# A change to a kernel

A Trainium2 kernel in raw Bass. Each change is traced through the code before it is run; then its result is given, and at the end why.

## The inputs

From the reference program:

~~~python
D_MODEL = 1024
BATCH = 1
SEQ = 256
DEPTH = 1
FOURIER_GROUPS = 4
FOURIER_CH = 128
FOURIER_WIDTH = FOURIER_GROUPS * FOURIER_CH
HEAD_DIM = 64
N_Q_HEADS = 8
N_KV_HEADS = 2
GQA_GROUP = N_Q_HEADS // N_KV_HEADS
ATTN_WIDTH = N_Q_HEADS * HEAD_DIM
KV_WIDTH = N_KV_HEADS * HEAD_DIM
MIX_WIDTH = FOURIER_WIDTH + ATTN_WIDTH
IN_WIDTH = FOURIER_WIDTH + ATTN_WIDTH + 2 * KV_WIDTH
WINDOW = 128
Q_BLOCK = 128
N_BUCKETS = 32
MAX_DISTANCE = 128
N_EXPERTS = 32
TOP_K = 4
D_EXPERT = D_MODEL
SWIGLU_ALPHA = 1.702
SWIGLU_LIMIT = 7.0
EXPERT_BLOCK = 256
NORM_EPS = 1e-5
QK_EPS = 1e-6
kernel_name = "hybrid_fnet_swa_moe_encoder"
_drawn_inputs = setup_inputs
def setup_inputs(seed: int = 0) -> dict:
    key = jax.random.key(seed)
    ks = jax.random.split(key, 20)
    f32 = jnp.float32
    nrm = lambda k, shape, scale: jax.random.normal(k, shape, f32) * scale
    return {
        "x": nrm(ks[0], (BATCH, SEQ, D_MODEL), 1.0),
        "norm1": 1.0 + nrm(ks[1], (DEPTH, D_MODEL), 0.02),
        "w_in": nrm(ks[2], (DEPTH, D_MODEL, IN_WIDTH), D_MODEL ** -0.5),
        "q_norm": 1.0 + nrm(ks[3], (DEPTH, HEAD_DIM), 0.02),
        "k_norm": 1.0 + nrm(ks[4], (DEPTH, HEAD_DIM), 0.02),
        "sinks": nrm(ks[5], (DEPTH, N_Q_HEADS), 0.5),
        "rel_bias": nrm(ks[6], (N_BUCKETS, N_Q_HEADS), 0.3),
        "w_fourier": nrm(ks[7], (DEPTH, FOURIER_GROUPS, FOURIER_CH, FOURIER_CH), FOURIER_CH ** -0.5),
        "g_fourier_out": 1.0 + nrm(ks[8], (DEPTH, FOURIER_WIDTH), 0.02),
        "g_attn_out": 1.0 + nrm(ks[9], (DEPTH, ATTN_WIDTH), 0.02),
        "w_out": nrm(ks[10], (DEPTH, MIX_WIDTH, D_MODEL), MIX_WIDTH ** -0.5),
        "norm2": 1.0 + nrm(ks[11], (DEPTH, D_MODEL), 0.02),
        "w_router": nrm(ks[12], (DEPTH, D_MODEL, N_EXPERTS), D_MODEL ** -0.5),
        "b_router": nrm(ks[13], (DEPTH, N_EXPERTS), 0.01),
        "w_gate_up": nrm(ks[14], (DEPTH, N_EXPERTS, D_MODEL, 2 * D_EXPERT), D_MODEL ** -0.5),
        "b_gate_up": nrm(ks[15], (DEPTH, N_EXPERTS, 2 * D_EXPERT), 0.01),
        "w_down": nrm(ks[16], (DEPTH, N_EXPERTS, D_EXPERT, D_MODEL), D_EXPERT ** -0.5),
        "b_down": nrm(ks[17], (DEPTH, N_EXPERTS, D_MODEL), 0.01),
    }
def setup_inputs(seed=0):
    import zlib
    import numpy as np
    out = dict(_drawn_inputs(seed))
    spreads = {}
    factors = {'k_norm': 2.71, 'sinks': 8.0, 'b_gate_up': 8.0, 'b_down': 8.0}
    for name, (base, spread) in spreads.items():
        noise = np.random.default_rng([zlib.crc32(name.encode()), seed]).standard_normal(out[name].shape)
        drawn = base * np.exp(spread * noise) if base else spread * noise
        out[name] = __import__('jax').numpy.asarray(drawn.astype(out[name].dtype))
    for name, factor in factors.items():
        out[name] = (out[name] * factor).astype(out[name].dtype)
    return out
~~~

## The kernel

This version passes the check below. Parts that the changes do not touch are left out, as marked.

~~~python
from contextlib import ExitStack
import concourse.bass as bass
import numpy as np
from concourse import mybir
F32 = mybir.dt.float32
F32R = mybir.dt.float32r
I32 = mybir.dt.int32
ALU = mybir.AluOpType
ACT = mybir.ActivationFunctionType
AX_X = mybir.AxisListType.X
P = 128
SEQ, D = 256, 1024
NT = SEQ // P
KD = D // P
G, FC = 4, 128
FW = G * FC
# ... lines 17 to 20 left out
NB, MAXD, WINDOW = 32, 128, 128
E, TOPK, DE = 32, 4, 1024
SLOTS = 64
PASSES = SEQ // SLOTS
NORM_EPS, QK_EPS = 1e-5, 1e-6
LIMIT, ALPHA = 7.0, 1.702
MASKED = -1e30
TILE = 512
GU_TILES, DN_TILES = 2 * DE // TILE, D // TILE
TILES = GU_TILES + DN_TILES
# ... lines 31 to 45 stand in the diff
def constants():
    c = np.zeros((P, NCONST), np.float32)
    def put(name, a):
        lo, hi = CONST[name]
        c[:a.shape[0], lo:hi] = a
    put("ident", np.eye(P))
    pos, ch = np.arange(SEQ), np.arange(FC)
    ang = 2 * np.pi * ((pos[:, None] * pos[None]) % SEQ) / SEQ
    rows = lambda a: a.reshape(NT, P, SEQ).transpose(1, 0, 2).reshape(P, NT * SEQ)
    put("cos_pos", rows(np.cos(ang)))
    put("msin_pos", rows(-np.sin(ang)))
    angc = 2 * np.pi * ((ch[:, None] * ch[None]) % FC) / FC
    ortho = 1.0 / np.sqrt(SEQ * FC)
    put("cos_ch", np.cos(angc) * ortho)
    put("sin_ch", np.sin(angc) * ortho)
# ... lines 61 to 63 left out
    half, exact = NB // 2, NB // 4
    m = np.zeros((NB + 1, EXT))
    for i in range(EXT):
# ... lines 67 to 72 left out
        while large < half - 1 and n * n >= exact * exact * 2 ** (large + 1 - exact):
            large += 1
        m[(half if rel > 0 else 0) + (n if n < exact else large), i] = 1
    put("bucket", m)
    put("iota", np.tile(np.arange(SLOTS), 2)[None].repeat(P, 0))
    put("fold", np.concatenate([np.eye(SLOTS)] * 2))
    return c
def hybrid_layer(nc, x, norm1, w_in, q_norm, k_norm, sinks, rel_bias, w_fourier, g_fourier_out, g_attn_out,
                 w_out, norm2, w_router, b_router, w_gate_up, b_gate_up, w_down, b_down, consts, bias_rows, out):
    base = -(-nc.sbuf_base // 64) * 64
# ... lines 83 to 94 stand in the diff
    k_t = sb("k_t", [SEQ], F32, 132)
    u_t = sb("u_t", [G, SEQ], F32, 133)
    ch_w = sb("ch_w", [G, 2, FC], F32, 137)
    w_f_sb = sb("w_f_sb", [G, FC], F32, 141)
# ... lines 99 to 110 stand in the diff
    pq = sb("pq", [NT, 2, FW], F32, 168)
    toep = sb("toep", [HQ, TOEP], F32, 176)
    mix_t = sb("mix_t", [KD, SEQ], F32, 168)
    norm2_sb = sb("norm2_sb", [D], F32, 184)
# ... lines 115 to 139 stand in the diff
    scrap = sb("scrap", [D], F32, 188)
    def c(name, rows=P):
        lo, hi = CONST[name]
        return const[0:rows, lo:hi]
    ident = c("ident")
    _n = [0]
    def cells(n):
        _n[0] += n
        assert _n[0] <= 224
        return small[:, _n[0] - n:_n[0]]
# ... lines 150 to 159 left out
    bank = [nc.alloc_psum_tensor(f"bank{i}", [P, 512], F32) for i in range(8)]
    acc = lambda t, h: bank[4 + 2 * t + h]
    sem = nc.alloc_semaphore
    x_in, const_in, rows_in, misc_in, bgu_in, wf_in = (sem(n) for n in ("x_in", "const_in", "rows_in", "misc_in", "bgu_in", "wf_in"))
    win_in = [sem(f"win_in{i}") for i in range(4)]
    wout_in, bias_out, toep_in, late_in = (sem(n) for n in ("wout_in", "bias_out", "toep_in", "late_in"))
    raw_in = [sem(f"raw_in{i}") for i in range(HALVES)]
    y_out = sem("y_out")
    names = """pe_small dve_small dve_step xt_ps xt_sb z_ps zu_sb z_sb_done cw_ps cw_sb qk_ready qkt_ps qkt_sb
        pq_ps pq_sb sq_done ss_ready rstd_ready score_ps score_sb max_done exp_done four_ps yf_sb pt_ps pt_sb
        pv_ps pv_sb ya_sb mixt_ps mixt_sb bgu_ps bgu_sb proj_ps x2_done x2_sq h2_ready h2t_ps h2t_sb logit_ps
        expl_in expl_out sel_ready rank_ps gates_ready picks_ready gt_ps gt_sb bdown_ps h2h_done h2l_done
        trips_ready consts_made rinv_ready""".split()
    s = {n: sem("s_" + n) for n in names}
# ... lines 174 to 190 stand in the diff
    block = nc.Block()
    block.__enter__()
    @block.sync
    def _(sp):
        for t in range(NT):
            sp.dma_start(x_sb[:, t, :], x[0, t * P:(t + 1) * P, :]).then_inc(x_in, 16)
        sp.dma_start(const[:, :], consts).then_inc(const_in, 16)
        for at, n, v in ((0, KD, norm1), (KD, G, g_fourier_out), (KD + G, AW // P, g_attn_out)):
            sp.dma_start(rows_sb[at:at + n, :], v.rearrange("l (a p) -> (l a) p", p=P)).then_inc(rows_in, 16)
        for at, v in ((16, q_norm), (17, k_norm)):
            for i in range(2):
                sp.dma_start(rows_sb[at:at + 1, i * HD:(i + 1) * HD], v).then_inc(rows_in, 16)
        sp.dma_start(rel_sb[0:NB, :], rel_bias).then_inc(misc_in, 16)
        w_in_v = w_in[0].rearrange("(k p) n -> p k n", p=P)
        for i in range(4):
            sp.dma_start(w_in_sb[:, 2 * i:2 * i + 2, :], w_in_v[:, 2 * i:2 * i + 2, :]).then_inc(win_in[i], 16)
            if i == 0:
                sp.dma_start(sink_sb, sinks.broadcast_to([P, HQ])).then_inc(misc_in, 16)
                sp.dma_start(b_router_sb, b_router.broadcast_to([P, E])).then_inc(misc_in, 16)
        sp.dma_start(w_f_sb[:, :, :], w_fourier[0].rearrange("g c d -> c g d")).then_inc(wf_in, 16)
        sp.dma_start(b_gu_rows[:, :, :], b_gate_up[0].rearrange("e (k n) -> (e k) n", k=KD)
# ... lines 212 to 247 stand in the diff
                sp.dma_start(out[0, t * P:(t + 1) * P, h * 512:(h + 1) * 512], x_sb[:, t, h * 512:(h + 1) * 512]).then_inc(y_out, 16)
        sp.wait_ge(y_out, 16 * 2 * NT)
    @block.gpsimd
    def _(pool):
        step = [0]
        def rsqrt(dst, src, n):
            nc.gpsimd.tensor_tensor(dst, src, half_neg[:, 0:n], ALU.pow).then_inc(s["rstd_ready"], 1)
        nc.gpsimd.memset(half_neg, -0.5).then_inc(pool_step, 1)
        nc.gpsimd.memset(picks[:, :, :], -1.0).then_inc(s["consts_made"], 1)
        pool.wait_ge(pool_step, 1)
# ... lines 258 to 260 left out
        rsqrt(rqk, ssqk, NT * (HQ + HKV))
        for n, (dst, src) in enumerate(((rstdf, ssf), (rstda, ssa), (rstd2, ss2))):
            for t in range(NT):
                pool.wait_ge(s["ss_ready"], 3 + 2 * n + t)
# ... lines 265 to 285 stand in the diff
            return nc.scalar.activation(dst, src, ACT.Copy, **k)
        a.wait_ge(x_in, 16 * NT)
        for t in range(NT):
            nc.scalar.activation(scrap[:, :], x_sb[:, t, :], ACT.Square, accum_out=ss1[:, t:t + 1]).then_inc(s["sq_done"], 1)
            a.wait_ge(s["sq_done"], t + 1)
        a.wait_ge(s["z_ps"], 1)
        for g in range(2):
            copy(u_t[:, 2 * g:2 * g + 2, :], bank[2 + g][:, :].rearrange("p (g n) -> p g n", g=2)).then_inc(s["zu_sb"], 1)
        for i in range(2):
            a.wait_ge(s["cw_ps"], i + 1)
            copy(ch_w[:, :, i, :], bank[i][:, :].rearrange("p (g n) -> p g n", g=G)).then_inc(s["cw_sb"], 1)
# ... lines 297 to 301 left out
        for t in range(NT):
            for b in range(2):
                a.wait_ge(s["pq_ps"], t + 1)
                copy(pq[:, t, :, 2 * b * FC:(2 * b + 2) * FC].rearrange("p m (g d) -> p g m d", g=2),
                     bank[2 * t + b][:, :].rearrange("p (g m d) -> p g m d", g=2, m=2), scale=rstd1[:, t:t + 1]).then_inc(s["pq_sb"], 1)
        def squares_of(src, dst):
            nc.scalar.activation(squares[:, 0:src.shape[-1]], src, ACT.Square, accum_out=dst).then_inc(s["sq_done"], 1)
# ... lines 309 to 314 left out
        def transposed_probs(qb):
            for g in range(4):
                a.wait_ge(s["pt_ps"], 4 * qb + g + 1)
                copy(probs_t[:, 2 * g:2 * g + 2, :, :], bank[2 + g % 2][:, :].rearrange("p (h k n) -> p h k n", h=2, k=NT)).then_inc(s["pt_sb"], 1)
# ... lines 319 to 324 left out
        copy(b_gu[:, :, :], bank[2][:, :].rearrange("p (j n) -> p j n", j=2)).then_inc(s["bgu_sb"], 1)
# ... lines 326 to 345 left out
        for k in range(G):
            ins = copy(mix_t[:, G + k, P:SEQ], bank[2][:, k * P:(k + 1) * P], scale=cols[:, KD + G + k:KD + G + k + 1])
# ... lines 348 to 353 left out
        for t in range(NT):
            for b in range(2):
                a.wait_ge(s["h2t_ps"], 2 * t + b + 1)
                copy(h2_t[:, 4 * b:4 * b + 4, t * P:(t + 1) * P], bank[(2 - 2 * t) + b][:, :].rearrange("p (k n) -> p k n", k=4)).then_inc(s["h2t_sb"], 1)
        for t in range(NT):
# ... lines 359 to 419 stand in the diff
        iteration(last_trip, True)
    @block.vector
    def _(v):
        n_step = [0]
# ... lines 424 to 431 left out
        def mean_eps(ssum, n, eps, *waits):
            nc.vector.tensor_scalar(ssum, ssum, 1.0 / n, eps, ALU.mult, ALU.add).then_inc(s["ss_ready"], 1)
        for k in range(KD):
            v.wait_ge(s["xt_ps"], k + 1)
            nc.vector.tensor_scalar(x_t[:, k, :], bank[k % 2][:, 0:SEQ], cols[:, k:k + 1], None, ALU.mult).then_inc(s["xt_sb"], 1)
# ... lines 437 to 441 left out
        for t in range(NT):
            nc.vector.tensor_scalar(z_sb[:, t, 0:AW].rearrange("p (c i d) -> p i c d", i=HKV, d=HD),
                                    bank[4 + 2 * t][:, :].rearrange("p (i c d) -> p i c d", i=HKV, d=HD),
                                    rstd1[:, t:t + 1], None, ALU.mult).then_inc(s["z_sb_done"], 1)
            nc.vector.tensor_scalar(z_sb[:, t, AW:QKV], bank[5 + 2 * t][:, 0:2 * KVW], rstd1[:, t:t + 1], None, ALU.mult).then_inc(s["z_sb_done"], 1)
# ... lines 447 to 453 left out
        for t in range(NT):
            qk = z_sb[:, t, 0:AW + KVW].rearrange("p (h d) -> p h d", d=HD)
            nc.vector.tensor_tensor(qk, qk, rqk[:, t * NH:(t + 1) * NH].unsqueeze(2).broadcast_to([P, NH, HD]), ALU.mult).then_inc(s["qk_ready"], 1)
        for t in range(NT):
            v.wait_ge(s["qkt_ps"], t + 1)
            nc.vector.tensor_scalar(q_t[:, :, t * P:(t + 1) * P], bank[4 + 2 * t][:, :].rearrange("p (c n) -> p c n", n=P),
                                    cols[:, 16:17], None, ALU.mult).then_inc(s["qkt_sb"], 1)
            nc.vector.tensor_scalar(k_t[:, t * P:(t + 1) * P], bank[5 + 2 * t][:, 0:P], cols[:, 17:18], None, ALU.mult).then_inc(s["qkt_sb"], 1)
        def scores(qb):
# ... lines 463 to 465 left out
            for g, h in enumerate((0, 4, 2, 6)):
# ... lines 467 to 469 left out
                nc.vector.scalar_tensor_tensor(out=probs[:, h:h + 2, :], in0=bank[4 + g][:, :].rearrange("p (h n) -> p h n", h=2),
                                               scalar=HD ** -0.5, in1=toep[:, h:h + 2, off:off + SEQ],
                                               op0=ALU.mult, op1=ALU.add).then_inc(s["score_sb"], 1)
# ... lines 473 to 479 left out
            nc.vector.tensor_tensor(sink_d, sink_sb, mx, ALU.subtract).then_inc(s["max_done"], 1)
        def attended(qb):
# ... lines 482 to 486 left out
            nc.vector.tensor_tensor(y_mix[:, qb, FW:D].rearrange("p (h d) -> p h d", d=HD),
                                    bank[qb][:, :].rearrange("p (h d) -> p h d", d=HD),
                                    rinv_q.unsqueeze(2).broadcast_to([P, HQ, HD]), ALU.mult).then_inc(s["pv_sb"], 1)
        def attention_norm(qb):
# ... lines 491 to 493 left out
            nc.vector.tensor_scalar(y_mix[:, qb, FW:D], y_mix[:, qb, FW:D], rstda[:, qb:qb + 1], None, ALU.mult).then_inc(s["ya_sb"], 1)
# ... lines 495 to 498 left out
        for t in range(NT):
            v.wait_ge(s["rstd_ready"], 3 + t)
            v.wait_ge(s["bgu_ps"], 1)
            nc.vector.tensor_scalar(y_mix[:, t, 0:FW], bank[t][:, :], rstdf[:, t:t + 1], None, ALU.mult).then_inc(s["yf_sb"], 1)
# ... lines 503 to 507 left out
        for t in range(NT):
            v.wait_ge(s["proj_ps"], t + 1)
            for h in range(2):
                xs = x_sb[:, t, h * 512:(h + 1) * 512]
                nc.vector.tensor_tensor(xs, bank[4 + 2 * t + h][:, :], xs, ALU.add).then_inc(s["x2_done"], 1)
# ... lines 513 to 516 left out
            nc.vector.scalar_tensor_tensor(out=h2[:, t, :], in0=x_sb[:, t, :], scalar=rstd2[:, t:t + 1], in1=norm2_sb[:, :],
                                           op0=ALU.mult, op1=ALU.mult).then_inc(s["h2_ready"], 1)
        lg, gt, eq, sel, excl, tmp, cond, dl, ex, gate, key = (route[:, i] for i in range(11))
# ... lines 520 to 528 left out
        first = top8[:, :, 0:1].broadcast_to([P, NT, E])
        nc.vector.tensor_tensor(dl, lg, first, ALU.subtract).then_inc(s["expl_in"], 1)
# ... lines 531 to 536 left out
        for n in range(5):
            src, dst = pad[n % 2], pad[(n + 1) % 2]
            step(nc.vector.tensor_tensor(dst[:, :, 16:48], src[:, :, 16:48], src[:, :, 16 - 2 ** n:48 - 2 ** n], ALU.add))
        step(nc.vector.tensor_tensor(excl, pad[1][:, :, 16:48], eq, ALU.subtract))
        step(nc.vector.tensor_tensor(cond, excl, over[:, 0:NT].unsqueeze(2).broadcast_to([P, NT, E]), ALU.is_lt))
        step(nc.vector.tensor_tensor(tmp, cond, eq, ALU.mult))
        nc.vector.tensor_tensor(sel, gt, tmp, ALU.add).then_inc(s["sel_ready"], 1)
        v.wait_ge(s["sel_ready"], 1)
        v.wait_ge(s["expl_out"], 1)
        step(nc.vector.tensor_tensor(ex, ex, sel, ALU.mult))
        step(nc.vector.tensor_reduce(over[:, NT:2 * NT], ex, AX_X, ALU.add))
        step(nc.vector.reciprocal(over[:, NT:2 * NT], over[:, NT:2 * NT]))
        nc.vector.tensor_tensor(gate, ex, over[:, NT:2 * NT].unsqueeze(2).broadcast_to([P, NT, E]), ALU.mult).then_inc(s["gates_ready"], 1)
        v.wait_ge(s["rank_ps"], 1)
        step(nc.vector.scalar_tensor_tensor(out=key, in0=bank[5][:, 0:NT * E].rearrange("p (t e) -> p t e", e=E), scalar=1.0,
                                            in1=sel, op0=ALU.add, op1=ALU.mult))
        v.wait_ge(s["consts_made"], 1)
        v.wait_ge(s["gates_ready"], 1)
# ... lines 555 to 561 stand in the diff
        for b in range(1, PASSES):
# ... lines 563 to 569 stand in the diff
        nc.vector.tensor_copy(gates_t[0:E, :], bank[7][0:E, 0:SEQ]).then_inc(s["gt_sb"], 1)
# ... lines 571 to 638 stand in the diff
                xs = x_sb[:, t, h * 512:(h + 1) * 512]
                nc.vector.tensor_tensor(xs, acc(t, h)[:, :], xs, ALU.add).then_inc(final_sb, 1)
    @block.tensor
    def _(pe):
        mm, tr = nc.tensor.matmul, nc.tensor.transpose
        pe.wait_ge(const_in, 16)
        pe.wait_ge(rows_in, 16 * 7)
        tr(bank[0][:, 0:18], rows_sb[0:18, :], c("ident", 18)[:, 0:18]).then_inc(s["pe_small"], 1)
        pe.wait_ge(misc_in, 16 * 3)
        pe.wait_ge(s["dve_small"], 1)
        mm(bank[1][0:HQ, :], rel_sb[0:NB + 1, :], c("bucket", NB + 1), start=True, stop=True).then_inc(s["pe_small"], 1)
# ... lines 650 to 659 left out
        for k in range(KD):
# ... lines 661 to 664 left out
            first, last = k == 0, k == KD - 1
# ... lines 666 to 674 left out
        pe.wait_ge(s["xt_sb"], KD)
        for i, name in enumerate(("cos_ch", "sin_ch")):
            mm(bank[i][:, :], c(name), w_f_sb[:, :, :].rearrange("p g d -> p (g d)"), start=True, stop=True).then_inc(s["cw_ps"], 1)
# ... lines 678 to 684 left out
        for t in range(NT):
# ... lines 686 to 689 left out
            tr(bank[5 + 2 * t][:, 0:P], z_sb[:, t, AW:AW + KVW], ident).then_inc(s["qkt_ps"], 1)
# ... lines 691 to 712 left out
        def attend(qb):
# ... lines 714 to 725 left out
            mm(bank[1 - qb][:, 0:HQ], c("flip"), rinv, start=True, stop=True).then_inc(s["pv_ps"], 1)
# ... lines 727 to 769 left out
        project(0, range(G, KD), False, True).then_inc(s["proj_ps"], 1)
# ... lines 771 to 774 left out
        project(1, range(G, KD), False, True).then_inc(s["proj_ps"], 1)
# ... lines 776 to 789 left out
        mm(bank[5][:, 0:E], c("before"), sel[:, 0, :], start=True, stop=True)
        mm(bank[5][:, E:2 * E], c("ones"), sel[:, 0, :], start=True, stop=False)
        mm(bank[5][:, E:2 * E], c("before"), sel[:, 1, :], start=False, stop=True)
        mm(bank[5][:, 2 * E:3 * E], c("ones"), sel[:, 0, :], start=True, stop=False)
        mm(bank[5][:, 2 * E:3 * E], c("ones"), sel[:, 1, :], start=False, stop=True).then_inc(s["rank_ps"], 1)
        pe.wait_ge(s["gates_ready"], 1)
        for t in range(NT):
            ins = tr(bank[7][0:E, t * P:(t + 1) * P], route[:, 9, t, :], ident)
        ins.then_inc(s["gt_ps"], 1)
        pe.wait_ge(s["gt_sb"], 1)
        for t in range(NT):
            for h in range(2):
# ... lines 802 to 874 stand in the diff
        iteration(last_trip, True).then_inc(scattered, 1)
    block.__exit__(None, None, None)
_INS = ["x", "norm1", "w_in", "q_norm", "k_norm", "sinks", "rel_bias", "w_fourier", "g_fourier_out", "g_attn_out", "w_out",
        "norm2", "w_router", "b_router", "w_gate_up", "b_gate_up", "w_down", "b_down"]
def kernel(**inputs):
# ... lines 880 to 883 left out
    given = {n: np.ascontiguousarray(inputs[n]) for n in _INS}
# ... lines 885 to 893 left out
~~~

## The check

Each version is built for the chip and then run in the instruction-level simulator with its race detector on. The run must end, and the outputs must be finite and agree with the reference within bounds. A version can fail by a data race, a semaphore race, a deadlock, NaN or inf, wrong values, a read of memory that it has not written, or a refusal by the build. The simulator fills memory that was never written with NaN and refuses most reads of bytes that still belong to an earlier tile.

## Change 1, to the kernel above

~~~diff
--- before.py
+++ after.py
@@ -31,15 +31,17 @@
 HALF_K = KD // 2
 HALVES = 2 * TILES
 HALF = HALF_K * TILE
-SPLIT_RING = 3
+HIGH_RING = 6
+PAIRS = GU_TILES // 2
 WIN_SLOT, P_SLOT, PT_SLOT = 7, 10, 11
+FIRST = 2 * GU_TILES
 AHEAD = 4
 TOEP = 3 * P
 EXT = TOEP + P
 CONST = {}
 _at = 0
-for _name, _n in (("ident", P), ("cos_pos", NT * SEQ), ("msin_pos", NT * SEQ), ("cos_ch", FC), ("sin_ch", FC),
-                  ("flip", P), ("before", P), ("ones", P), ("bucket", EXT), ("iota", 2 * SLOTS), ("fold", SLOTS)):
+for _name, _n in (("ident", P), ("iota", 2 * SLOTS), ("fold", SLOTS), ("cos_pos", NT * SEQ), ("msin_pos", NT * SEQ), ("cos_ch", FC), ("sin_ch", FC),
+                  ("flip", P), ("before", P), ("ones", P), ("bucket", EXT)):
     CONST[_name] = (_at, _at + _n)
     _at += _n
 NCONST = _at
@@ -83,12 +85,12 @@
     KB = 1024
     def sb(name, shape, dt, at):
         return nc.alloc_sbuf_tensor_at(name, [P, *shape], dt, offset=base + int(at * KB))
-    raw = sb("raw", [HALVES, HALF], F32, 0)
+    raw = [sb(f"raw{q}", [HALF], F32, 8 * q) for q in range(HALVES)]
     w_in_sb = sb("w_in_sb", [KD, INW], F32, 8 * WIN_SLOT)
     probs = sb("probs", [HQ, SEQ], F32, 8 * P_SLOT)
     probs_t = sb("probs_t", [HQ, NT, P], F32, 8 * PT_SLOT)
-    high = sb("high", [SPLIT_RING, HALF], F32R, 96)
-    low = sb("low", [SPLIT_RING, HALF], F32R, 120)
+    low = [sb(f"low{q}", [HALF], F32R, 8 * q) for q in range(HALVES)]
+    high = [sb(f"high{q}", [HALF], F32R, 96 + 8 * q) for q in range(HIGH_RING)]
     w_out_sb = sb("w_out_sb", [KD, D], F32, 96)
     q_t = sb("q_t", [HQ // 2, SEQ], F32, 128)
     b_down_sb = sb("b_down_sb", [D], F32, 128)
@@ -99,12 +101,13 @@
     route = sb("route", [11, NT, E], F32, 141)
     x_sb = sb("x_sb", [NT, D], F32, 144)
     const = sb("const", [NCONST], F32, 152)
+    ae = sb("ae", [KD, 2 * SLOTS], F32R, 153.5)
     b_gu = sb("b_gu", [2, E * KD], F32, 162)
     picks = sb("picks", [E * PASSES + 1, 2 * NT], F32, 164)
     rows_sb = sb("rows_sb", [P], F32, 166.125)
     cols = sb("cols", [18], F32, 166.625)
     small = sb("small", [224], F32, 166.75)
-    trips = sb("trips", [2], I32, 167.875)
+    trips = sb("trips", [4], I32, 167.875)
     h2_high = sb("h2_high", [NT, D], F32R, 168)
     h2_low = sb("h2_low", [NT, D], F32R, 176)
     x_t = sb("x_t", [KD, SEQ], F32, 168)
@@ -115,25 +118,24 @@
     xe = sb("xe", [KD, 2 * SLOTS], F32R, 184)
     z_sb = sb("z_sb", [NT, QKV], F32, 188)
     h2 = sb("h2", [NT, D], F32, 188)
-    ae = sb("ae", [KD, 2 * SLOTS], F32R, 188)
+    guf = sb("guf", [8 * SLOTS], F32, 188)
+    gate_c = sb("gate_c", [4 * SLOTS], F32, 190)
+    up_c = sb("up_c", [4 * SLOTS], F32, 191)
     gu_sb = sb("gu_sb", [2, TILE], F32, 192)
     b_gu_rows = sb("b_gu_rows", [2, 2 * P], F32, 194)
     y_mix = sb("y_mix", [NT, D], F32, 194)
     h2_t = sb("h2_t", [KD, SEQ], F32, 196)
     y_sb = sb("y_sb", [DN_TILES, TILE], F32, 196)
-    guf = sb("guf", [4 * SLOTS], F32, 200)
-    gate_c = sb("gate_c", [2 * SLOTS], F32, 201)
-    up_c = sb("up_c", [2 * SLOTS], F32, 201.5)
-    prod = sb("prod", [2 * SLOTS], F32, 202)
-    sig = sb("sig", [2 * SLOTS], F32, 202.5)
-    act = sb("act", [2 * SLOTS], F32, 203)
+    prod = sb("prod", [4 * SLOTS], F32, 200)
+    half_sig = sb("half_sig", [4 * SLOTS], F32, 201)
+    act = sb("act", [4 * SLOTS], F32, 202)
     squares = sb("squares", [NT * (AW + KVW)], F32, 202)
     ext_sb = sb("ext_sb", [EXT], F32, 202)
     w_router_sb = sb("w_router_sb", [KD, E], F32, 205.5)
     scatter = sb("scatter", [SEQ], F32, 203.5)
     hot = sb("hot", [NT, SLOTS], F32R, 204.5)
     hot_gate = sb("hot_gate", [NT, 2 * SLOTS], F32, 205)
-    pick_now = sb("pick_now", [2 * NT], F32, 206)
+    pick_now = sb("pick_now", [2, 2 * NT], F32, 206)
     rel_sb = sb("rel_sb", [HQ], F32, 206.5)
     counts = sb("counts", [2, NT, 16 + E], F32, 206.625)
     gates_t = sb("gates_t", [SEQ], F32, 202)
@@ -174,17 +176,20 @@
     high_split, low_split, half_used = sem("high_split"), sem("low_split"), sem("half_used")
     tile_copied, rows_ps, rows_copied = sem("tile_copied"), sem("rows_ps"), sem("rows_copied")
     fold_ps, fold_read, gate_ready, sig_ready, act_ready = (sem(n) for n in ("fold_ps", "fold_read", "gate_ready", "sig_ready", "act_ready"))
+    gates_by_token = sem("gates_by_token")
     hot_ready, scat_ps, scat_sb, pool_step, moe_step, scattered, pool_turn = (sem(n) for n in ("hot_ready", "scat_ps", "scat_sb", "pool_step", "moe_step", "scattered", "pool_turn"))
     final_sb = sem("final_sb")
     w_gu_v = w_gate_up[0].rearrange("e (k p) n -> e p k n", p=P)
     w_dn_v = w_down[0].rearrange("e (k p) n -> e p k n", p=P)
-    def load_half(sp, e, q):
-        tile, part = q // 2, q % 2
-        src = w_gu_v if tile < GU_TILES else w_dn_v
-        n = TILE * (tile if tile < GU_TILES else tile - GU_TILES)
-        src = src[bass.ds(e, 1)].rearrange("a p k n -> (a p) k n")[:, HALF_K * part:HALF_K * (part + 1), n:n + TILE]
-        sp.dma_start(raw[:, q, :].rearrange("p (k n) -> p k n", n=TILE), src).then_inc(raw_in[q], 16)
-    BANK = {"gu0": 0, "gu1": 1, "gu2": 0, "gu3": 1, "rows_high": 0, "dn0": 1, "dn1": 0, "rows_low": 1}
+    ORDER = [("gu", 0), ("gu", 1), ("dn", 0), ("dn", 1), ("gu", 2), ("gu", 3)]
+    def place(r):
+        return (FIRST + r) % HALVES, (FIRST + r) // HALVES
+    def number(i, r):
+        return i * HALVES + (FIRST + r)
+    def load_half(sp, e, what, tile, part, slot):
+        src = w_gu_v if what == "gu" else w_dn_v
+        src = src[bass.ds(e, 1)].rearrange("a p k n -> (a p) k n")[:, HALF_K * part:HALF_K * (part + 1), TILE * tile:TILE * (tile + 1)]
+        sp.dma_start(raw[slot][:, :].rearrange("p (k n) -> p k n", n=TILE), src).then_inc(raw_in[slot], 16)
     def load_trips(eng):
         eng.wait_ge(s["trips_ready"], 1)
         return eng.value_load(trips[0:1, 1:2], min_val=E - 1, max_val=E * PASSES - 1)
@@ -212,36 +217,44 @@
                      .rearrange("(t r) n -> r t n", r=P)).then_inc(bgu_in, 16)
         sp.wait_ge(s["dve_small"], 2)
         sp.dma_start(bias_rows, ext_sb[0:HQ, :]).then_inc(bias_out, 16)
-        for q in range(3):
-            load_half(sp, 0, q)
+        def first(a, b):
+            for q in range(a, b):
+                if q < FIRST:
+                    load_half(sp, 0, "gu", q // 2, q % 2, q)
+                else:
+                    what, tile = ORDER[(q - FIRST) // 2]
+                    load_half(sp, 1, what, tile, q % 2, q)
+        first(0, 3)
         sp.wait_ge(bias_out, 16)
         shifted = bass.AP(tensor=bias_rows.tensor, offset=bias_rows.offset, ap=[[1, P], [EXT, HQ], [1, TOEP]])
         sp.dma_start(toep[:, :, :], shifted).then_inc(toep_in, 16)
-        for q in range(3, WIN_SLOT):
-            load_half(sp, 0, q)
+        first(3, WIN_SLOT)
         sp.dma_start(w_out_sb[:, :, :], w_out[0].rearrange("(k p) n -> p k n", p=P)).then_inc(wout_in, 16)
         sp.wait_ge(s["z_ps"], 1)
-        for q in range(WIN_SLOT, P_SLOT):
-            load_half(sp, 0, q)
+        first(WIN_SLOT, P_SLOT)
         sp.wait_ge(s["score_ps"], 2)
         sp.dma_start(b_down_sb[0:E, :], b_down[0]).then_inc(late_in, 16)
         sp.dma_start(w_router_sb[:, :, :], w_router[0].rearrange("(k p) n -> p k n", p=P)).then_inc(late_in, 16)
         sp.wait_ge(s["score_sb"], 8)
         sp.dma_start(norm2_sb[:, :], norm2.broadcast_to([P, D])).then_inc(late_in, 16)
         sp.wait_ge(s["pv_ps"], 2)
-        for q in range(P_SLOT, HALVES):
-            load_half(sp, 0, q)
-        def stream(i):
-            for q in range(HALVES):
-                sp.wait_ge(low_split, i * HALVES + (q + 1 - HALVES))
-                load_half(sp, i % E, q)
-        with sp.Fori(1, E) as i:
+        first(P_SLOT, HALVES)
+        def stream(i, a=0):
+            for r in range(a, HALVES):
+                what, tile = ORDER[r // 2]
+                sp.wait_ge(half_used, i * HALVES + (FIRST + r + 1))
+                load_half(sp, (i + (2 if what == "gu" else 1)) % E, what, tile, r % 2, place(r)[0])
+        stream(-1, AHEAD)
+        with sp.Fori(0, E - 2) as i:
             stream(i)
         sp.wait_ge(s["trips_ready"], 1)
-        n_trips = sp.value_load(trips[0:1, 0:1], min_val=E, max_val=E * PASSES)
-        with sp.If(n_trips > E):
-            with sp.Fori(E, n_trips) as i:
+        next_to_last = sp.value_load(trips[0:1, 2:3], min_val=E - 2, max_val=E * PASSES - 2)
+        with sp.If(next_to_last > E - 2):
+            with sp.Fori(E - 2, next_to_last) as i:
                 stream(i)
+        for r in range(2 * DN_TILES):
+            sp.wait_ge(half_used, next_to_last * HALVES + (FIRST + r + 1))
+            load_half(sp, E - 1, "dn", r // 2, r % 2, place(r)[0])
         for t in range(NT):
             for h in range(2):
                 sp.wait_ge(final_sb, 2 * t + h + 1)
@@ -265,21 +278,32 @@
                 rsqrt(dst[:, t:t + 1], src[:, t:t + 1], 1)
         step[0] = 1
         iota = c("iota")
-        def pick(j, steps):
-            nc.gpsimd.tensor_copy(pick_now[:, :], picks[:, bass.ds(j, 1), :].rearrange("p a n -> p (a n)")).then_inc(pool_step, 1)
+        def pick(which, j, steps):
+            nc.gpsimd.tensor_copy(pick_now[:, which, :], picks[:, bass.ds(j, 1), :].rearrange("p a n -> p (a n)")).then_inc(pool_step, 1)
             pool.wait_ge(pool_step, steps)
             pool.sem_inc(pool_turn, 1)
+        def tokens(j, steps):
+            pick(0, j, steps)
             for t in range(NT):
-                nc.gpsimd.tensor_scalar(hot[:, t, :], iota[:, 0:SLOTS], pick_now[:, t:t + 1], None, ALU.is_equal)
-                last = nc.gpsimd.tensor_scalar(hot_gate[:, t, :], iota, pick_now[:, t:t + 1], pick_now[:, NT + t:NT + t + 1],
+                last = nc.gpsimd.tensor_scalar(hot[:, t, :], iota[:, 0:SLOTS], pick_now[:, 0, t:t + 1], None, ALU.is_equal)
+            last.then_inc(hot_ready, 1)
+        def gates(j, steps):
+            pick(1, j, steps)
+            for t in range(NT):
+                last = nc.gpsimd.tensor_scalar(hot_gate[:, t, :], iota, pick_now[:, 1, t:t + 1], pick_now[:, 1, NT + t:NT + t + 1],
                                                ALU.is_equal, ALU.mult)
-            last.then_inc(hot_ready, 1)
+            last.then_inc(gates_by_token, 1)
         pool.wait_ge(s["picks_ready"], 1)
-        pick(0, 2)
+        tokens(0, 2)
+        pool.wait_ge(rows_ps, 2)
+        tokens(1, 3)
+        gates(0, 4)
         last_trip = load_trips(pool)
         with pool.Fori(0, last_trip) as i:
+            pool.wait_ge(rows_ps, i * 2 + 4)
+            tokens(i + 2, i * 2 + 5)
             pool.wait_ge(scat_ps, i + 1)
-            pick(i + 1, i + 3)
+            gates(i + 1, i * 2 + 6)
     @block.scalar
     def _(a):
         def copy(dst, src, **k):
@@ -359,61 +383,81 @@
             copy(h2_high[:, t, :], h2[:, t, :]).then_inc(s["h2h_done"], 1)
         a.wait_ge(s["expl_in"], 1)
         nc.scalar.activation(route[:, 8], route[:, 7], ACT.Exp).then_inc(s["expl_out"], 1)
-        def rows(part):
-            copy(xe[:, :, part * SLOTS:(part + 1) * SLOTS], bank[part][:, :].rearrange("p (k n) -> p k n", k=KD)).then_inc(rows_copied, 1)
-        def split_high(i, q, nth, first=False):
-            a.wait_ge(raw_in[q], (i + 1) * 16)
-            if not first:
-                a.wait_ge(half_used, nth)
-            copy(high[:, q % SPLIT_RING, :], raw[:, q, :]).then_inc(high_split, 1)
-        split_high(0, 0, 0, True)
-        split_high(0, 1, 0, True)
+        def rows(j, part):
+            a.wait_ge(rows_ps, j * 2 + (part + 1))
+            copy(xe[:, :, part * SLOTS:(part + 1) * SLOTS], bank[2 + part][:, :].rearrange("p (k n) -> p k n", k=KD)).then_inc(rows_copied, 1)
+        def split(slot, fills, n, fresh=False):
+            a.wait_ge(raw_in[slot], fills * 16)
+            if not fresh:
+                a.wait_ge(half_used, n - (HIGH_RING - 1))
+            copy(high[slot % HIGH_RING][:, :], raw[slot][:, :]).then_inc(high_split, 1)
+        def gate_up(t, halves, n):
+            a.wait_ge(half_used, halves)
+            copy(gu_sb[:, n % 2, :], bank[t % 2][:, :]).then_inc(tile_copied, 1)
+        def sigmoid(n):
+            a.wait_ge(gate_ready, n)
+            nc.scalar.activation(half_sig[:, :], gate_c[:, :], ACT.Tanh, scale=ALPHA / 2).then_inc(sig_ready, 1)
+        for n in range(2):
+            split(n, 1, n, True)
         for part in range(2):
-            a.wait_ge(rows_ps, part + 1)
-            rows(part)
-        split_high(0, 2, 0, True)
-        split_high(0, 3, 1)
+            rows(0, part)
+        split(2, 1, 2, True)
+        split(3, 1, 3, True)
+        a.wait_ge(s["bdown_ps"], 1)
+        split(4, 1, 4, True)
+        a.wait_ge(s["trips_ready"], 1)
+        split(5, 1, 5, True)
+        for n in range(GU_TILES):
+            if n == 2:
+                a.wait_ge(fold_ps, 1)
+            gate_up(n, 2 * (n + 1), n)
+            for m in range(6 + 2 * n, 8 + 2 * n):
+                if m < HALVES:
+                    split(m, 1, m)
+            if n == 2:
+                sigmoid(1)
+        rows(1, 0)
+        rows(1, 1)
+        sigmoid(2)
         def iteration(i, last):
-            def tile_done(n):
-                a.wait_ge(half_used, i * HALVES + 2 * (n + 1))
-            def gate_up(n):
-                tile_done(n)
-                copy(gu_sb[:, n % 2, :], bank[BANK[f"gu{n}"]][:, :]).then_inc(tile_copied, 1)
-            def sigmoid(n):
-                a.wait_ge(gate_ready, i * GU_TILES + (n + 1))
-                nc.scalar.activation(sig[:, :], gate_c[:, :], ACT.Sigmoid, scale=ALPHA).then_inc(sig_ready, 1)
-            def split(q):
-                split_high(i, q, i * HALVES + (q - 2))
-            gate_up(0)
-            split(4)
-            split(5)
-            gate_up(1)
-            a.wait_ge(scat_ps, i + 1)
-            copy(scatter[:, :], bank[3][:, 2 * P:4 * P]).then_inc(scat_sb, 1)
-            split(6)
-            sigmoid(0)
-            split(7)
-            gate_up(2)
-            split(8)
-            sigmoid(1)
-            split(9)
-            gate_up(3)
-            split(10)
-            sigmoid(2)
-            if not last:
-                a.wait_ge(rows_ps, i * 2 + 3)
-                rows(0)
-            sigmoid(3)
-            split(11)
-            for m in range(DN_TILES):
-                tile_done(GU_TILES + m)
-                copy(y_sb[:, m, :], bank[BANK[f"dn{m}"]][:, :]).then_inc(tile_copied, 1)
-                if not last:
-                    if m == 1:
-                        a.wait_ge(rows_ps, i * 2 + 4)
-                        rows(1)
-                    for q in (2 * m, 2 * m + 1):
-                        split_high(i + 1, q, i * HALVES + (HALVES + q - 2))
+            def half(r):
+                slot, before = place(r)
+                split(slot, i + (1 + before), number(i, r))
+            def down(tile, m):
+                a.wait_ge(half_used, number(i, 2 * tile + 2))
+                copy(y_sb[:, m, :], bank[tile % 2][:, :]).then_inc(tile_copied, 1)
+            def scatter_rows():
+                a.wait_ge(scat_ps, i + 1)
+                copy(scatter[:, :], bank[3][:, 0:SEQ]).then_inc(scat_sb, 1)
+            if last:
+                scatter_rows()
+                down(0, 0)
+                down(1, 1)
+                return
+            gate_up(0, number(i, 2), 0)
+            half(4)
+            half(5)
+            gate_up(1, number(i, 4), 1)
+            scatter_rows()
+            half(6)
+            half(7)
+            down(2, 0)
+            half(8)
+            half(9)
+            sigmoid(i * PAIRS + (PAIRS + 1))
+            down(3, 1)
+            half(10)
+            half(11)
+            gate_up(4, number(i, 10), 2)
+            half(12)
+            half(13)
+            a.wait_ge(half_used, number(i, 12))
+            rows(i + 2, 0)
+            gate_up(5, number(i, 12), 3)
+            rows(i + 2, 1)
+            half(14)
+            half(15)
+            sigmoid(i * PAIRS + (PAIRS + 2))
         last_trip = load_trips(a)
         with a.Fori(0, last_trip) as i:
             iteration(i, False)
@@ -555,7 +599,7 @@
         for b in range(PASSES):
             for t in range(NT):
                 nc.vector.tensor_scalar(picks[:, b * E:(b + 1) * E, t], key[:, t, :], -1.0 - SLOTS * b, None, ALU.add)
-                ins = nc.vector.tensor_copy(picks[:, b * E:(b + 1) * E, NT + t], gate[:, t, :])
+                ins = nc.vector.tensor_scalar(picks[:, b * E:(b + 1) * E, NT + t], gate[:, t, :], 0.5, None, ALU.mult)
             if b == 0:
                 ins.then_inc(s["picks_ready"], 1)
         step(nc.vector.tensor_reduce(n_max[0:1, 0:1], bank[5][0:1, NT * E:(NT + 1) * E], AX_X, ALU.max))
@@ -563,7 +607,7 @@
             ins = nc.vector.tensor_scalar(n_max[0:1, b:b + 1], n_max[0:1, 0:1], float(SLOTS * b), float(E), ALU.is_gt, ALU.mult)
         step(ins)
         step(nc.vector.tensor_reduce(n_max[0:1, 0:1], n_max[0:1, 1:PASSES], AX_X, ALU.add))
-        for n in range(2):
+        for n in range(3):
             ins = nc.vector.tensor_scalar(trips[0:1, n:n + 1], n_max[0:1, 0:1], float(E - n), None, ALU.add)
         ins.then_inc(s["trips_ready"], 1)
         v.wait_ge(s["gt_ps"], 1)
@@ -571,68 +615,55 @@
         for t in range(NT):
             v.wait_ge(s["h2h_done"], t + 1)
             nc.vector.tensor_tensor(h2_low[:, t, :], h2[:, t, :], h2_high[:, t, :].bitcast(F32), ALU.subtract).then_inc(s["h2l_done"], 1)
-        def split_low(q, nth, ring=None):
-            v.wait_ge(high_split, nth)
-            if ring is not None:
-                v.wait_ge(half_used, ring)
-            nc.vector.tensor_tensor(low[:, q % SPLIT_RING, :], raw[:, q, :], high[:, q % SPLIT_RING, :].bitcast(F32),
-                                    ALU.subtract).then_inc(low_split, 1)
+        def split(slot, n):
+            v.wait_ge(high_split, n + 1)
+            nc.vector.tensor_tensor(low[slot][:, :], raw[slot][:, :], high[slot % HIGH_RING][:, :].bitcast(F32), ALU.subtract).then_inc(low_split, 1)
+        def inputs(e, a, n):
+            v.wait_ge(fold_ps, n + 1)
+            T = bank[2][:, :].rearrange("p (j c s) -> p j c s", j=2, c=4)
+            bias = b_gu[:, :, bass.ds(e * KD + 4 * a, 4)].unsqueeze(3).broadcast_to([P, 2, 4, SLOTS])
+            nc.vector.tensor_tensor(guf[:, :].rearrange("p (j c s) -> p j c s", j=2, c=4), T, bias, ALU.add).then_inc(fold_read, 1)
+            v.wait_ge(fold_read, n + 1)
+            nc.vector.tensor_scalar(gate_c[:, :], guf[:, 0:4 * SLOTS], LIMIT, None, ALU.min).then_inc(gate_ready, 1)
+            nc.vector.tensor_scalar(up_c[:, :], guf[:, 4 * SLOTS:8 * SLOTS], LIMIT, -LIMIT, ALU.min, ALU.max).then_inc(moe_step, 1)
+            v.wait_ge(gate_ready, n + 1)
+            v.wait_ge(moe_step, 4 * n + 1)
+            nc.vector.scalar_tensor_tensor(out=prod[:, :], in0=up_c[:, :], scalar=1.0, in1=gate_c[:, :],
+                                           op0=ALU.add, op1=ALU.mult).then_inc(moe_step, 1)
+        def outputs(a, n):
+            v.wait_ge(sig_ready, n + 1)
+            v.wait_ge(moe_step, 4 * n + 2)
+            nc.vector.scalar_tensor_tensor(out=act[:, :], in0=half_sig[:, :], scalar=1.0, in1=prod[:, :],
+                                           op0=ALU.add, op1=ALU.mult).then_inc(moe_step, 1)
+            v.wait_ge(moe_step, 4 * n + 3)
+            a4 = act[:, :].rearrange("p (c s) -> p c s", c=4)
+            to = ae[:, 4 * a:4 * a + 4, :]
+            hi, lo = to[:, :, 0:SLOTS], to[:, :, SLOTS:2 * SLOTS]
+            nc.vector.tensor_copy(hi, a4).then_inc(moe_step, 1)
+            v.wait_ge(moe_step, 4 * n + 4)
+            nc.vector.tensor_tensor(lo, a4, hi.bitcast(F32), ALU.subtract).then_inc(act_ready, 1)
         v.wait_ge(s["bdown_ps"], 1)
-        for q in range(3):
-            split_low(q, q + 1)
-        split_low(3, 4, 1)
-        STEPS = 5 * GU_TILES
-        def iteration(i, last):
-            e = i % E
-            def inputs(n):
-                at = lambda m: i * STEPS + (5 * n + m)
-                v.wait_ge(fold_ps, i * GU_TILES + (n + 1))
-                T = bank[2 + n % 2][:, 0:4 * SLOTS].rearrange("p (j c s) -> p j c s", j=2, c=2)
-                bias = b_gu[:, :, bass.ds(e * KD + 2 * n, 2)].unsqueeze(3).broadcast_to([P, 2, 2, SLOTS])
-                nc.vector.tensor_tensor(guf[:, :].rearrange("p (j c s) -> p j c s", j=2, c=2), T, bias, ALU.add).then_inc(fold_read, 1)
-                v.wait_ge(fold_read, i * GU_TILES + (n + 1))
-                nc.vector.tensor_scalar(gate_c[:, :], guf[:, 0:2 * SLOTS], LIMIT, None, ALU.min).then_inc(gate_ready, 1)
-                nc.vector.tensor_scalar(up_c[:, :], guf[:, 2 * SLOTS:4 * SLOTS], LIMIT, -LIMIT, ALU.min, ALU.max).then_inc(moe_step, 1)
-                v.wait_ge(gate_ready, i * GU_TILES + (n + 1))
-                v.wait_ge(moe_step, i * 4 * GU_TILES + (4 * n + 1))
-                nc.vector.scalar_tensor_tensor(out=prod[:, :], in0=up_c[:, :], scalar=1.0, in1=gate_c[:, :],
-                                               op0=ALU.add, op1=ALU.mult).then_inc(moe_step, 1)
-            def outputs(n):
-                v.wait_ge(sig_ready, i * GU_TILES + (n + 1))
-                v.wait_ge(moe_step, i * 4 * GU_TILES + (4 * n + 2))
-                nc.vector.tensor_tensor(act[:, :], prod[:, :], sig[:, :], ALU.mult).then_inc(moe_step, 1)
-                v.wait_ge(moe_step, i * 4 * GU_TILES + (4 * n + 3))
-                a2 = act[:, :].rearrange("p (c s) -> p c s", c=2)
-                hi, lo = ae[:, 2 * n:2 * n + 2, 0:SLOTS], ae[:, 2 * n:2 * n + 2, SLOTS:2 * SLOTS]
-                nc.vector.tensor_copy(hi, a2).then_inc(moe_step, 1)
-                v.wait_ge(moe_step, i * 4 * GU_TILES + (4 * n + 4))
-                nc.vector.tensor_tensor(lo, a2, hi.bitcast(F32), ALU.subtract).then_inc(act_ready, 1)
-            def split(q):
-                split_low(q, i * HALVES + (q + 1), i * HALVES + (q - 2))
-            split(4)
-            split(5)
-            inputs(0)
-            split(6)
-            outputs(0)
-            split(7)
-            inputs(1)
-            split(8)
-            outputs(1)
-            split(9)
-            inputs(2)
-            split(10)
-            outputs(2)
-            inputs(3)
-            outputs(3)
-            split(11)
-            if not last:
-                for q in range(AHEAD):
-                    split_low(q, i * HALVES + (HALVES + q + 1), i * HALVES + (HALVES + q - 2))
         v.wait_ge(s["bgu_sb"], 1)
+        for n in range(HALVES):
+            split(n, n)
+            if n == 9:
+                inputs(0, 0, 0)
+            if n == 10:
+                outputs(0, 0)
+        inputs(0, 1, 1)
+        outputs(1, 1)
         last_trip = load_trips(v)
         with v.Fori(0, last_trip) as i:
-            iteration(i, False)
-        iteration(last_trip, True)
+            for r in range(AHEAD, AHEAD + HALVES):
+                split(place(r)[0], number(i, r))
+                if r == 8:
+                    inputs((i + 1) % E, 0, i * PAIRS + PAIRS)
+                if r == 10:
+                    v.wait_ge(half_used, number(i, 8))
+                    outputs(0, i * PAIRS + PAIRS)
+                if r == 14:
+                    inputs((i + 1) % E, 1, i * PAIRS + (PAIRS + 1))
+            outputs(1, i * PAIRS + (PAIRS + 1))
         for t in range(NT):
             for h in range(2):
                 v.wait_ge(scattered, 1)
@@ -802,73 +833,96 @@
                 ins = mm(acc(t, h)[:, :], gates_t[0:E, t * P:(t + 1) * P], b_down_sb[0:E, h * 512:(h + 1) * 512],
                          start=True, stop=False, skip_group_check=True)
         ins.then_inc(s["bdown_ps"], 1)
-        def pick(h2_part, b):
+        def pick(j, part):
+            pe.wait_ge(hot_ready, j + 1)
             for k in range(KD):
                 for t in range(NT):
-                    ins = mm(bank[b][:, k * SLOTS:(k + 1) * SLOTS], h2_part[:, t, k * P:(k + 1) * P], hot[:, t, :],
+                    ins = mm(bank[2 + part][:, k * SLOTS:(k + 1) * SLOTS], (h2_high, h2_low)[part][:, t, k * P:(k + 1) * P], hot[:, t, :],
                              start=t == 0, stop=t == NT - 1)
             ins.then_inc(rows_ps, 1)
+        def tile(n, first, slots, rows):
+            m = 0
+            b = bank[(n if isinstance(n, int) else first[2]) % 2]
+            for part in range(2):
+                if rows is not xe_rows:
+                    pe.wait_ge(act_ready, first[1] + (part + 1))
+                for ready, half in ((high_split, high[slots[part] % HIGH_RING]), (low_split, low[slots[part]])):
+                    pe.wait_ge(ready, first[0] + (part + 1))
+                    for kk in range(HALF_K):
+                        ins = mm(b[:, :], rows(HALF_K * part + kk), half[:, kk * TILE:(kk + 1) * TILE],
+                                 start=m == 0, stop=m == 2 * KD - 1)
+                        m += 1
+                ins.then_inc(half_used, 1)
+        def fold(n, copied):
+            pe.wait_ge(tile_copied, copied)
+            if not isinstance(n, int) or n > 0:
+                pe.wait_ge(fold_read, n)
+            for a in range(2):
+                src = gu_sb[:, a, :].rearrange("p (c f j) -> p j c f", c=2, j=2)
+                for j in range(2):
+                    for ch in range(2):
+                        at = (4 * j + 2 * a + ch) * SLOTS
+                        ins = mm(bank[2][:, at:at + SLOTS], src[:, j, ch], c("fold"), start=True, stop=True)
+            ins.then_inc(fold_ps, 1)
+        def xe_rows(k):
+            return xe[:, k, :]
         pe.wait_ge(s["h2l_done"], NT)
-        pe.wait_ge(hot_ready, 1)
-        pick(h2_high, 0)
-        pick(h2_low, 1)
+        pick(0, 0)
+        pick(0, 1)
+        pe.wait_ge(rows_copied, 2)
+        for n in range(GU_TILES):
+            if n >= 2:
+                pe.wait_ge(tile_copied, n - 1)
+            tile(n, (2 * n,), (2 * n, 2 * n + 1), xe_rows)
+            if n == 2:
+                fold(0, 2)
+                pe.wait_ge(fold_read, 1)
+                pick(1, 0)
+                pick(1, 1)
+        pe.wait_ge(rows_copied, 3)
+        fold(1, 4)
         def iteration(i, last):
             def copied(n):
-                pe.wait_ge(tile_copied, i * TILES + (n + 1))
-            def tile(what, n, rows):
-                b, m = BANK[what], 0
-                for part in range(2):
-                    q = 2 * n + part
-                    if n >= GU_TILES:
-                        pe.wait_ge(act_ready, i * GU_TILES + 2 * (part + 1))
-                    for ready, ring in ((high_split, high), (low_split, low)):
-                        pe.wait_ge(ready, i * HALVES + (q + 1))
-                        for kk in range(HALF_K):
-                            ins = mm(bank[b][:, :], rows[:, HALF_K * part + kk, :],
-                                     ring[:, q % SPLIT_RING, kk * TILE:(kk + 1) * TILE], start=m == 0, stop=m == 2 * KD - 1)
-                            m += 1
-                    ins.then_inc(half_used, 1)
-            def fold(n):
+                pe.wait_ge(tile_copied, i * TILES + (GU_TILES + n + 1))
+            def ae_rows(k):
+                return ae[:, k, :]
+            def product(n, rows):
+                copied(n - 2)
+                tile(None, (number(i, 2 * n), i * PAIRS, n), (place(2 * n)[0], place(2 * n + 1)[0]), rows)
+            def gates_by_slot():
+                pe.wait_ge(gates_by_token, i + 1)
+                for t in range(NT):
+                    ins = tr(bank[3][:, t * P:(t + 1) * P], hot_gate[:, t, :], ident)
+                ins.then_inc(scat_ps, 1)
+            def scatter_rows(m, n):
                 copied(n)
-                if n >= 2:
-                    pe.wait_ge(fold_read, i * GU_TILES + (n - 1))
-                if n == 1:
-                    pe.wait_ge(scat_sb, i + 1)
-                src = gu_sb[:, n % 2, :].rearrange("p (c f j) -> p j c f", c=2, j=2)
-                for j in range(2):
-                    for ch in range(2):
-                        ins = mm(bank[2 + n % 2][:, (2 * j + ch) * SLOTS:(2 * j + ch + 1) * SLOTS], src[:, j, ch], c("fold"),
-                                 start=True, stop=True)
-                ins.then_inc(fold_ps, 1)
-            pe.wait_ge(rows_copied, i * 2 + 2)
-            tile("gu0", 0, xe)
-            tile("gu1", 1, xe)
-            pe.wait_ge(hot_ready, i + 1)
-            for t in range(NT):
-                ins = tr(bank[3][:, (2 + t) * P:(3 + t) * P], hot_gate[:, t, :], ident)
-            ins.then_inc(scat_ps, 1)
-            fold(0)
-            tile("gu2", 2, xe)
-            fold(1)
-            tile("gu3", 3, xe)
-            fold(2)
-            if not last:
-                pe.wait_ge(hot_ready, i + 2)
-                pick(h2_high, 0)
-            fold(3)
-            tile("dn0", 4, ae)
-            if not last:
-                pe.wait_ge(rows_copied, i * 2 + 3)
-            tile("dn1", 5, ae)
-            if not last:
-                copied(4)
-                pick(h2_low, 1)
-            for m in range(DN_TILES):
-                copied(GU_TILES + m)
+                pe.wait_ge(scat_sb, i + 1)
                 for t in range(NT):
                     ins = mm(acc(t, m)[:, :], scatter[:, t * P:(t + 1) * P], y_sb[:, m, :], start=False, stop=False,
                              skip_group_check=True)
-            return ins
+                return ins
+            pe.wait_ge(rows_copied, i * 2 + 4)
+            if last:
+                gates_by_slot()
+                product(0, ae_rows)
+                product(1, ae_rows)
+                scatter_rows(0, 0)
+                return scatter_rows(1, 1)
+            product(0, xe_rows)
+            product(1, xe_rows)
+            gates_by_slot()
+            product(2, ae_rows)
+            fold(i * PAIRS + PAIRS, i * TILES + (GU_TILES + 2))
+            product(3, ae_rows)
+            scatter_rows(0, 2)
+            product(4, xe_rows)
+            pe.wait_ge(fold_read, i * PAIRS + (PAIRS + 1))
+            pick(i + 2, 0)
+            pick(i + 2, 1)
+            product(5, xe_rows)
+            scatter_rows(1, 3)
+            pe.wait_ge(rows_copied, i * 2 + 5)
+            fold(i * PAIRS + (PAIRS + 1), i * TILES + (GU_TILES + 6))
         last_trip = load_trips(pe)
         with pe.Fori(0, last_trip) as i:
             iteration(i, False)
~~~

### Trace

1. Hunks in order.
- Constants: `HIGH_RING = 6`, `PAIRS = 2`, `FIRST = 8`; `iota` and `fold` move next to `ident`.
- SBUF: `raw` and `low` become 12 buffers each at 8q KB; `high` is six at 96..144; `ae` goes to 153.5, inside `const`; `trips` has 4 cells; `guf`, `gate_c`, `up_c`, `prod`, `act` grow; `pick_now` has two rows.
- New semaphore `gates_by_token`; new `ORDER`, `place`, `number`, `load_half`.
- sync: new stream of halves with experts i+2 and i+1.
- gpsimd: separate `tokens` and `gates`.
- scalar: prologue, new iteration, Tanh for Sigmoid.
- vector: gates times 0.5, third trip count, paired inputs/outputs.
- tensor: prologue, folds into bank 2, picks into banks 2 and 3.

2. Does `ae` hit a live constant? `ident`, `iota`, `fold` take 320 floats, 1280 B, ending at 153.25. `ae` is 8*128*4 = 4096 B, 153.5..157.5. It covers `cos_pos`, `msin_pos` and half of `cos_ch`. `flip` starts at 1600 floats, 158.25. The covered tables feed the Fourier part, which precedes `v.wait_ge(s["bdown_ps"], 1)`, and the first `ae` write follows that wait. The constants end at 2496 floats, 161.75, below `b_gu` at 162. The later readers use only `ident`, `iota` and `fold`.

3. `low[q]` lies exactly on `raw[q]`. The subtraction reads and writes the same elements in place. Scalar's read of raw is finished by `v.wait_ge(high_split, n + 1)`. A refill waits for `half_used`, incremented by PE after both the high and the low products.

4. Does `high` overwrite something live? `high[0..3]` cover `w_out_sb`, dead before `h2` exists. `high[4]`, 128..136, covers `b_down_sb`; `split(4...)` follows `a.wait_ge(s["bdown_ps"], 1)`. `high[5]`, 136..144, covers `route` (141..143.75). The vector reads of `key` and `gate` for all passes precede `trips_ready`, with `step(...)` waits between, and PE's transpose of the gates precedes `bdown_ps`. Scalar waits for both before `split(5...)`.

5. Other space. `guf` 188..190, `gate_c` 190..191, `up_c` 191..192 touch `h2`, dead after `h2l_done`, which PE waits for before any fold. `prod`, `half_sig`, `act` at 200..203 touch `h2_t` and `gates_t`; the latter is read before `bdown_ps`. `trips` ends at 167.89, under 168. `pick_now` is 32 B at 206, over the router weights, used before `picks_ready`.

6. Loads. Numbers 0..7 are gate-up of expert 0. `first` fills slots 8..11 with `ORDER[0..1]` of expert 1. `stream(-1, 4)`: r=4 waits half_used 1, slot (12)%12=0, dn0 of expert 0. r=8 waits 5, slot 4, gu2 of expert 1. `stream(0)` r=0 waits 9, which is number(0,0)=8 finished, slot 8, gu0 of expert 2. For 32 trips L=31: `Fori(0, E - 2)` ends at i=29, filling trip 30. `next_to_last`=30; the tail waits 369.. and loads dn of expert 31 into slots 8..11. With more passes L+1 is still a multiple of 32, so expert E-1 is right.

7. Scalar's fills: slot 0 at r=4, `i + (1 + before)` = 2 for i=0, the second fill. r=12: slot 8, before=1, again 2, trip 1's r=0. A `high` slot is number%6, since 12 is a multiple of 6; the wait n-5 means number n-6 is done. The prologue splits 0..11, and the loop continues at number(0,4)=12. Trip L needs only r=0..3, split as 12..15 in trip L-1.

8. Prologue for a cycle. Tiles 0 and 1 need splits 0..3; tile 2 needs tile_copied 1 and splits 4,5. Scalar at n=2 waits fold_ps 1. PE issues `fold(0, 2)` right after tile 2 with tile_copied 2, already given. Vector waits for that fold only at n=9; scalar produced split 9 in its n=1 turn. Scalar splits 10, 11, then `sigmoid(1)`, served by `inputs(0,0,0)`. PE's `fold_read` 1 and `hot_ready` 2 come from vector and gpsimd. Tile 3, `rows(1,0)` (rows_ps 3), rows_copied 3 and `fold(1, 4)` then follow. No circle.

9. Trip i. PE products 0,1 need r=0..3. Scalar copies 0 and 1 and splits 4..7 around `scatter_rows`; PE gives scat_ps before product 2. Scalar's `down(2,0)` waits number(i,6), then halves 8,9. Vector splits 8 and waits fold_ps 2i+3, issued after product 2 with tile_copied 6i+6. `sigmoid` waits gate_ready 2i+3, supplied there. Product 3 needs only r=6,7. Vector at r=10 waits number(i,8), products 0..3, before touching `ae`. Half 10 comes after `down(3,1)`. PE product 4 needs 8,9; the pick waits fold_read 2i+3; product 5 needs 10,11. Scalar's rows, `gate_up(5)`, halves 14,15 and the last fold resolve likewise. It runs through for i=0, i=15 and i=L-1.

10. Is `xe` overwritten while product 5 reads it? Scalar waits `half_used` >= `number(i, 12)`, all of r=0..11, before `rows(i + 2, 0)`. In the prologue `gate_up(3, 8, 3)` does this.

11. Banks. Bank 2: a fold waits for the previous `fold_read`; the pick waits 2i+3; the second fold waits rows_copied 2i+5. Bank 3: the gate transposes follow rows_copied 2i+4, and the pick follows `scat_sb` i+1, waited in `scatter_rows(0, 2)`. Banks 0/1: `copied(n - 2)`, for n=0 6i+3, trip i-1's tile 4. Eight fold blocks of 64 fill 512 columns; each is one matmul with start, so clearing the bank's written bits harms no open sum (the Trainium skill's PSUM page says data stay).

12. `gu_sb`: `gate_up(2)` of the prologue waits fold_ps 1. In a trip `gate_up(0)` waits a half issued after the previous fold, and matmuls complete in order (the Trainium skill's TensorE page).

13. gpsimd counts: memset 1, tokens(0) 2, tokens(1) 3, gates(0) 4, then 2i+5 and 2i+6. `hot` is rewritten after rows_ps 2i+4, the pick of i+1; `hot_gate` after scat_ps i+1. The same waits cover the rows of `pick_now`. The largest j is 126+2=128, within 129 entries, and passes above 0 are complete at `trips_ready`. gates_by_token reaches L+1.

14. Vector temporaries: moe_step gives 4n+1..4n+4; act_ready after prologue is 2, and trip i adds 2i+3 and 2i+4, while the down halves wait 2i+1 and 2i+2. `half_sig` is rewritten after gate_ready of the next inputs, issued after outputs waited 4n+3. `y_sb` and `scatter` are rewritten only after later PE increments.

15. Values. g*sigmoid(1.702g) = g*0.5*(1+tanh(0.851g)); the 0.5 sits in `picks`. `gates_t` for the down bias comes from unscaled `gate`. Column j,a,ch maps to chunk 4a+2·tile+ch: at=(4j+2a+ch)*64 has tile index a, and the bias starts at e*8+4a. Correct.

16. Last trip: gates, products 0 and 1 on slots 8..11, copies 0 and 1; `return scatter_rows(1, 1)` yields the instruction that carries `scattered`. Index expressions such as `4 * n` and `n - 5` on loop values rely on builder arithmetic not printed.

17. Weighing: no fault was found. The riskiest new access is `ae` and `high[5]` over constants and `route`; the latter is closed by `a.wait_ge(s["trips_ready"], 1)` together with the `bdown_ps` wait. The forecast is a pass, with remaining risk in a missed ordering or the builder.

Verdict before the run: it passes the check (chance of passing: 87 in 100).

### Result

The version passed the check.

## Why change 1 passed

A near version was refused by the build:

~~~text
AssertionError: a register-held lhsT / LDWEIGHTS address is not supported with float32r operands
  line 924, in _: iteration(i, False)
  line 912, in iteration: product(2, ae_rows)
  line 888, in product: tile(None, (number(i, 2 * n), i * PAIRS, n), (place(2 * n)[0], place(2 * n + 1)[0]), rows)
  line 851, in tile: ins = mm(b[:, :], rows(HALF_K * part + kk), parts[:, ring, kk * TILE:(kk + 1) * TILE],
~~~

From that version to this one (the hunks that bear on the fault; 15 others are left out):

~~~diff
--- before.py
+++ after.py
@@ -102,5 +102,5 @@
     x_sb = sb("x_sb", [NT, D], F32, 144)
     const = sb("const", [NCONST], F32, 152)
-    ae = sb("ae", [2 * KD, 2 * SLOTS], F32R, 153.5)
+    ae = sb("ae", [KD, 2 * SLOTS], F32R, 153.5)
     b_gu = sb("b_gu", [2, E * KD], F32, 162)
     picks = sb("picks", [E * PASSES + 1, 2 * NT], F32, 164)
@@ -182,5 +182,5 @@
     w_gu_v = w_gate_up[0].rearrange("e (k p) n -> e p k n", p=P)
     w_dn_v = w_down[0].rearrange("e (k p) n -> e p k n", p=P)
-    ORDER = [("gu", 0), ("gu", 1), ("dn", 0), ("gu", 2), ("gu", 3), ("dn", 1)]
+    ORDER = [("gu", 0), ("gu", 1), ("dn", 0), ("dn", 1), ("gu", 2), ("gu", 3)]
     def place(r):
         return (FIRST + r) % HALVES, (FIRST + r) // HALVES
@@ -635,5 +638,5 @@
             v.wait_ge(moe_step, 4 * n + 3)
             a4 = act[:, :].rearrange("p (c s) -> p c s", c=4)
-            to = ae[:, bass.ds(e % 2 * KD + 4 * a, 4), :]
+            to = ae[:, 4 * a:4 * a + 4, :]
             hi, lo = to[:, :, 0:SLOTS], to[:, :, SLOTS:2 * SLOTS]
             nc.vector.tensor_copy(hi, a4).then_inc(moe_step, 1)
@@ -657,8 +660,9 @@
                     inputs((i + 1) % E, 0, i * PAIRS + PAIRS)
                 if r == 10:
-                    outputs(i + 1, 0, i * PAIRS + PAIRS)
+                    v.wait_ge(half_used, number(i, 8))
+                    outputs(0, i * PAIRS + PAIRS)
                 if r == 14:
                     inputs((i + 1) % E, 1, i * PAIRS + (PAIRS + 1))
-            outputs(i + 1, 1, i * PAIRS + (PAIRS + 1))
+            outputs(1, i * PAIRS + (PAIRS + 1))
         for t in range(NT):
             for h in range(2):
@@ -876,12 +877,14 @@
             if n == 2:
                 fold(0, 2)
-        pick(1, 0)
+                pe.wait_ge(fold_read, 1)
+                pick(1, 0)
+                pick(1, 1)
+        pe.wait_ge(rows_copied, 3)
         fold(1, 4)
-        pick(1, 1)
         def iteration(i, last):
             def copied(n):
                 pe.wait_ge(tile_copied, i * TILES + (GU_TILES + n + 1))
             def ae_rows(k):
-                return ae[:, bass.ds(i % 2 * KD + k, 1), :].rearrange("p a s -> p (a s)")
+                return ae[:, k, :]
             def product(n, rows):
                 copied(n - 2)
@@ -906,5 +909,4 @@
                 scatter_rows(0, 0)
                 return scatter_rows(1, 1)
-            pe.wait_ge(rows_copied, i * 2 + 4)
             product(0, xe_rows)
             product(1, xe_rows)
~~~

The easy break is `ae`, the stationary operand of the down products, kept in F32R. In this version `ae_rows` returns `ae[:, k, :]` with a Python `k`, so its address is fixed inside `pe.Fori`. The near version used `ae[:, bass.ds(i % 2 * KD + k, 1), :]`, where `i` is the loop register. The build stopped in `product(2, ae_rows)` with "a register-held lhsT / LDWEIGHTS address is not supported with float32r operands". That rule comes from the message.

Fixing the address also halves `ae` to one generation, so new activations overwrite rows that down products read. Moving `("dn", 1)` of `ORDER` ahead of `("gu", 2)` too makes products 2 and 3 the readers. `v.wait_ge(half_used, number(i, 8))`, that is 12i+16, holds `outputs(0, ...)` until products 0 to 3 are complete. The later `outputs(1, ...)` is behind the same wait. What removing that wait would do was not run.

The `half_used` increments sit on matmuls, and the TensorE page has matmuls complete in program order. The rings already had Python slot indices from `place`, so splitting `raw`, `low` and `high` into lists is likely not what cured this refusal.

On a chip. No chip run of this version is shown, and a pass in the simulator leaves that open.

The trace in hindsight. Steps 9 and 14 carry the `ae` reuse: the wait for `number(i, 8)`, then `act_ready` 2i+1 and 2i+2 for the down halves. Both recount correctly. The trace never asked whether a float32r stationary address was static; step 16 left loop-value arithmetic to the builder, and the pass settles that doubt for the forms used here.

Step 2 is false in "It covers `cos_pos`": `ae` spans floats 384 to 1407 of `const`, while `cos_pos` starts at 320, so its first 64 floats are spared. The conclusion stands, since the Fourier tables are dead by then.

Step 12 names only `gate_up(0)` in a trip; `gate_up(4, number(i, 10), 2)` also reuses `gu_sb`, after product 4, which PE issues behind the fold.

To carry over. When a loop-carried float32r buffer feeds a matmul as lhsT, check that its address holds no loop register. If it is reduced to one generation for that, check that its writer waits for the last product that reads the old one.
